# A change to a kernel

A Trainium2 kernel in raw Bass. Each change is traced through the code before it is run; then its result is given, and at the end why.

## The inputs

From the reference program:

~~~python
D_MODEL = 1024
BATCH = 1
SEQ = 512
DEPTH = 2
N_A_LAYERS = DEPTH // 2
N_B_LAYERS = DEPTH - N_A_LAYERS
D_FF = 4 * D_MODEL
NORM_EPS = 1e-6
NEG = -1e30
DIFF_HEAD_DIM = 64
DIFF_HEADS = D_MODEL // (2 * DIFF_HEAD_DIM)
Q_BLOCK = 128
REL_BUCKETS = 32
REL_MAX_DIST = 128
REL_HEADS = 2 * DIFF_HEADS
NSA_HEAD_DIM = 64
NSA_HEADS = D_MODEL // NSA_HEAD_DIM
NSA_KV_HEADS = 4
NSA_GROUP = NSA_HEADS // NSA_KV_HEADS
CMP_LEN = 32
CMP_STRIDE = 16
CMP_HIDDEN = 256
SLC_LEN = 64
SLC_TOPK = 16
SLC_FORCED_LOCAL = 2
FORCE_BONUS = 1e4
WINDOW = 512
NSA_Q_BLOCK = 32
NSA_IN_COLS = NSA_HEADS * NSA_HEAD_DIM + 3 * NSA_HEADS
KV_COLS = 6 * NSA_KV_HEADS * NSA_HEAD_DIM
N_A = DEPTH // 2
N_B = DEPTH - N_A
PLE_DIM = 256
EPS = 1e-6
ROPE_THETA = 10000.0
A_HEADS = 4
A_DQK = 128
A_DV = 256
A_QK = A_HEADS * A_DQK
A_VW = A_HEADS * A_DV
A_CONV = 4
A_CHUNK = 64
A_COLS = 2 * A_QK + 3 * A_VW + 2 * A_HEADS
B_KV_HEADS = 4
B_HD = 128
DILATED_GROUPS = ((128, 1), (512, 4), (2048, 16))
def setup_inputs(seed=0):
    out = dict(first_inputs(seed))
    for name, value in second_inputs(seed + 1).items():
        if name != "x":
            out[name + "_2"] = value
    return out
def setup_inputs(seed=0):
    import zlib
    import numpy as np
    out = dict(_drawn_inputs(seed))
    spreads = {}
    factors = {'attn_norm': 5.327,
     'mlp_norm': 2.79,
     'a_subln': 6.844,
     'kv_ada_b': 6.995,
     'kv_norm': 8.0,
     'cmp_pos': 4.37,
     'final_norm': 2.691,
     'norm_kv_2': 4.522,
     'knorm_2': 8.0,
     'norm_b_2': 4.578,
     'qnorm_b_2': 8.0,
     'ple_norm_2': 5.075}
    for name, (base, spread) in spreads.items():
        noise = np.random.default_rng([zlib.crc32(name.encode()), seed]).standard_normal(out[name].shape)
        drawn = base * np.exp(spread * noise) if base else spread * noise
        out[name] = __import__('jax').numpy.asarray(drawn.astype(out[name].dtype))
    for name, factor in factors.items():
        out[name] = (out[name] * factor).astype(out[name].dtype)
    return out
~~~

## The kernel

This version passes the check below. Parts that the changes do not touch are left out, as marked.

~~~python
import math
from contextlib import ExitStack
import numpy as np
import concourse.bass as bass
from concourse import mybir
F32 = mybir.dt.float32
F32R = mybir.dt.float32r
ALU = mybir.AluOpType
ACT = mybir.ActivationFunctionType
AX = mybir.AxisListType
P = 128
T = 512
D = 1024
KC = D // P
# ... lines 15 to 24 left out
LAM_INIT = 0.8 - 0.6 * math.exp(-0.3 * 0)
# ... lines 26 to 39 left out
COLS = [("attn_norm", 16), ("mlp_norm", 16), ("kv_norm", 8), ("final_norm", 8), ("ada_b", 112), ("norm_a", 8),
        ("norm_kv", 8), ("norm_b", 8), ("ple_norm", 16), ("hnorm", 8), ("conv", 32), ("subln", 1),
# ... lines 42 to 86 left out
def lay_out(i):
# ... lines 88 to 112 left out
    parts = {
# ... lines 114 to 116 left out
        "conv": i["conv_a_2"][0], "subln": i["a_subln"], "knorm": i["knorm_2"], "knorm_s": swapped(i["knorm_2"]),
# ... lines 118 to 135 left out
def place(nc, ctx):
# ... lines 137 to 174 left out
    s("one", [P, 4])
# ... lines 176 to 195 left out
    s("cc", [P, 4, 4])
    s("ssq", [P, 32])
    t("lamb", [P, 4, HD], "misc", 11 * K)
# ... lines 199 to 270 left out
def program(nc, d, out):
    ctx = ExitStack()
    with ctx:
        sb = place(nc, ctx)
        x, hH, hL, raw, wH, wL, tmp, rstd = (sb[n] for n in ("x", "hH", "hL", "raw", "wH", "wL", "tmp", "rstd"))
        cols, mods, ident, one = sb["cols"], sb["mods"], sb["ident"], sb["one"]
        bank = ctx.enter_context(nc.psum_tensor("bank", [P, 8, T], F32))
        fscr = nc.dram_tensor("bias_rows", (HEADS, 640), F32, kind="Internal").ap()
        sems = {}
        def sem(name):
            if name not in sems:
                sems[name] = ctx.enter_context(nc.semaphore(name))
            return sems[name]
        raw_in = [sem(f"raw_in{i}") for i in range(2)]
        w_hi, w_lo = sem("w_hi"), sem("w_lo")
        half_used = sem("half_used")
        acc_free = [sem(f"acc_free{i}") for i in range(2)]
        ada_in = [sem(f"ada_in{i}") for i in range(2)]
        ada_used = sem("ada_used")
        par_in, x_in = sem("par_in"), sem("x_in")
        sq_done, stat_mm, ln_done, rstd_done = sem("sq_done"), sem("stat_mm"), sem("ln_done"), sem("rstd_done")
        tmp_done, hf_done, h_hi, h_lo = sem("tmp_done"), sem("hf_done"), sem("h_hi"), sem("h_lo")
        ready = sem("ready")
        silu_e, cb_ready = sem("silu_e"), sem("cb_ready")
        mod_ready = sem("mod_ready")
        f_mm, f_row, f_out, bt_in, bt_mm, bt_out = (
            sem("f_mm"), sem("f_row"), sem("f_out"), sem("bt_in"), sem("bt_mm"), sem("bt_out"))
        lam_s, lam_e, lam_ready = sem("lam_s"), sem("lam_e"), sem("lam_ready")
        out_done = sem("out_done")
        def col(name, c=0):
            return cols[:, COL0[name] + c:COL0[name] + c + 1]
        def mod(c):
            return mods[:, c:c + 1]
        def hi(act, n):
            act.wait_ge(raw_in[n % 2], 16 * (n // 2 + 1))
            if n >= 2:
                act.wait_ge(half_used, n - 1)
            act.activation(wH[:, n % 2, :], raw[:, n % 2, :], ACT.Copy).then_inc(w_hi, 1)
        def lo(dve, n):
            dve.wait_ge(w_hi, n + 1)
            dve.tensor_tensor(wL[:, n % 2, :], raw[:, n % 2, :], wH[:, n % 2, :].bitcast(F32),
                              ALU.subtract).then_inc(w_lo, 1)
        def acc_wait(pe, a):
            if a >= 2:
                pe.wait_ge(acc_free[a % 2], 4 * (a // 2))
        def evac(eng, a, m):
            return bank[:, 4 * (a % 2) + m, :], acc_free[a % 2]
        def three(pe, o, l, r, start, stop):
            pe.matmul(o, l[0], r[0], start=start, stop=False)
            pe.matmul(o, l[0], r[1], start=False, stop=False)
            return pe.matmul(o, l[1], r[0], start=False, stop=stop)
        def wpart(s, k, c0, n, width=512):
            a = k * width + c0
            return wH[:, s, a:a + n], wL[:, s, a:a + n]
        def tile_mm(pe, a, n0, xs=None, tok=False, hbase=None, between=None):
            xh, xl = xs or (hH, hL)
            acc_wait(pe, a)
            for j in range(2):
                pe.wait_ge(w_lo, n0 + j + 1)
                s = (n0 + j) % 2
                for kk in range(4):
                    k = 4 * j + kk
                    if hbase is not None:
                        pe.wait_ge(h_lo, hbase + k + 1)
                    for m in range(4):
                        o = bank[:, 4 * (a % 2) + m, :]
                        if tok:
                            l = (xh[:, k, m * P:(m + 1) * P], xl[:, k, m * P:(m + 1) * P])
                            r = wpart(s, kk, 0, 512)
                        else:
                            l, r = wpart(s, kk, m * P, P), (xh[:, k, :], xl[:, k, :])
                        last = three(pe, o, l, r, k == 0, k == KC - 1)
                last.then_inc(half_used, 1)
                if j == 0 and between:
                    between()
        def stats_act(act, s, xwait, next_a, chunks=range(KC)):
            for c in chunks:
                q = KC * s + c
                xwait(act, c)
                if c >= 3:
                    act.wait_ge(stat_mm, q - 2)
                act.activation(tmp[:, c % 3, :], x[:, c, :], ACT.Square).then_inc(sq_done, 1)
            if c < KC - 1:
                return
            act.wait_ge(stat_mm, KC * s + KC)
            act.activation(rstd[:, :], bank[:, 4 * (next_a % 2), :], ACT.Ln, bias=one[:, 1:2]).then_inc(ln_done, 1)
            act.wait_ge(ln_done, s + 1)
            act.activation(rstd[:, :], rstd[:, :], ACT.Exp, scale=-0.5).then_inc(rstd_done, 1)
# ... lines 359 to 365 stand in the diff
                          start=(c == 0), stop=(c == KC - 1)).then_inc(stat_mm, 1)
        def apply_dve(dve, p, s):
            def product(c):
                dve.tensor_tensor(tmp[:, c % 3, :], x[:, c, :], rstd[:, :], ALU.mult).then_inc(tmp_done, 1)
            def rest(c):
                dve.wait_ge(h_hi, KC * p + c + 1)
                dve.tensor_tensor(hL[:, c, :], tmp[:, c % 3, :], hH[:, c, :].bitcast(F32),
                                  ALU.subtract).then_inc(h_lo, 1)
            dve.wait_ge(rstd_done, s + 1)
            product(0)
            product(1)
            for c in range(KC):
                if c + 2 < KC:
                    if c >= 1:
                        dve.wait_ge(h_lo, KC * p + c)
                    product(c + 2)
                rest(c)
        def apply_act(act, p, scale, shift, free=None):
            for c in range(KC):
                q = KC * p + c
                act.wait_ge(tmp_done, q + 1)
                b = shift(c) if shift else 0.0
                act.activation(tmp[:, c % 3, :], tmp[:, c % 3, :], ACT.Identity, bias=b,
                               scale=scale(c)).then_inc(hf_done, 1)
                act.wait_ge(hf_done, q + 1)
                if c == 0 and free:
                    free(act)
                act.activation(hH[:, c, :], tmp[:, c % 3, :], ACT.Copy).then_inc(h_hi, 1)
        EARLY, LATE = range(4), range(4, KC)
        def xw_loaded(eng, c):
            eng.wait_ge(x_in, 16)
        def xw_evac(a0):
            def w(eng, c):
                a = a0 + c // 4
                eng.wait_ge(acc_free[a % 2], 4 * (a // 2) + c % 4 + 1)
            return w
        def residual_dve(dve, a, c0, gate):
            for m in range(4):
                o, freed = evac(dve, a, m)
                if gate is None:
                    dve.tensor_tensor(x[:, c0 + m, :], o, x[:, c0 + m, :], ALU.add).then_inc(freed, 1)
                    continue
                dve.scalar_tensor_tensor(out=x[:, c0 + m, :], in0=o, scalar=gate(c0 + m), in1=x[:, c0 + m, :],
                                         op0=ALU.mult, op1=ALU.add).then_inc(freed, 1)
        def ada_sum(dve, slot, dst):
            return dve.tensor_tensor_reduce(slot, slot, sb["cb"][:, :], 1.0, 0.0, ALU.mult, ALU.add, dst)
        def ada_dve(dve, k, dst=None):
            j = k - ADA_FIRST
            dve.wait_ge(ada_in[j % 2], 16 * (j // 2 + 1))
            ada_sum(dve, sb["adab"][:, j % 2, :], mod(k) if dst is None else dst).then_inc(ada_used, 1)
        def ada_load(sp, k):
            j = k - ADA_FIRST
            if j >= 2:
                sp.wait_ge(ada_used, j - 1)
            sp.dma_start(sb["adab"][:, j % 2, :], d["ada"][k]).then_inc(ada_in[j % 2], 16)
        def load_half(sp, n):
            if n >= N_HALF:
                return
            if n >= 2:
                sp.wait_ge(w_lo, n - 1)
            sp.dma_start(raw[:, n % 2, :], d["wts"][n]).then_inc(raw_in[n % 2], 16)
        block = ctx.enter_context(nc.Block())
        A_TILE = {"a_in": 0, "a_out": 6, "mlp0": 8, "kv": 24, "b_in": 27, "b_out": 29, "mlp1": 31, "m_in": 47,
                  "m_out": 55, "ple0g": 57, "ple0p": 59, "kv2": 61, "d_in": 63, "d_out": 67, "ple1g": 69, "ple1p": 71}
        s_mm, s_max, p_exp, p_ratio, p_mix, t_mm, t_out, o_mm, o_out, o_sq = (sem(n) for n in (
            "s_mm", "s_max", "p_exp", "p_ratio", "p_mix", "t_mm", "t_out", "o_mm", "o_out", "o_sq"))
        r_ln, r_exp, o_norm, p_inv = (sem(n) for n in ("r_ln", "r_exp", "o_norm", "p_inv"))
        y_t, y_hi, y_lo = (sem(n) for n in ("y_t", "y_hi", "y_lo"))
        qT, kT, vA, sA, ptA, oA = (sb[n] for n in ("qT", "kT", "vA", "sA", "ptA", "oA"))
        pA = [sb["pA0"], sb["pA1"]]
        nm, rs, cc, ssq = sb["nm"], sb["rs"], sb["cc"], sb["ssq"]
        PAIRS = NT * A_H
        def pslot(u, w):
            return pA[(u // 2) % 2][:, u % 2, 0:w]
        def diff_pe(pe):
            pe.wait_ge(acc_free[1], 4 * 3)
            pe.wait_ge(acc_free[0], 4 * 3)
            def scores(v):
                i, h = divmod(v, A_H)
                w = (i + 1) * P
# ... lines 446 to 489 left out
        def diff_dve(dve):
            dve.wait_ge(bt_out, HEADS)
            dve.wait_ge(lam_ready, 2)
            def bias_max(v):
                i, h = divmod(v, A_H)
                w = (i + 1) * P
                for m in range(2):
# ... lines 497 to 500 left out
                    dve.tensor_tensor_reduce(sA[:, m, 0:w], bank[:, u % 3, 0:w],
                                             sb['bt'][:, 2 * h + m, T - w:T], -SCALE, BIG, ALU.add, ALU.min,
                                             nm[:, u:u + 1]).then_inc(s_max, 1)
            def mix(v):
# ... lines 505 to 507 left out
                c = cc[:, v % 4, :]
# ... lines 509 to 512 left out
                dve.scalar_tensor_tensor(out=c[:, 3:4], in0=rs[:, 2 * v:2 * v + 1], scalar=one[:, 2:3],
                                         in1=c[:, 1:2], op0=ALU.mult, op1=ALU.mult).then_inc(p_ratio, 1)
                dve.wait_ge(p_ratio, v + 1)
                dve.scalar_tensor_tensor(out=pslot(2 * v, w), in0=pslot(2 * v + 1, w), scalar=c[:, 3:4],
                                         in1=pslot(2 * v, w), op0=ALU.mult, op1=ALU.add).then_inc(p_mix, 1)
# ... lines 518 to 523 left out
            def tail(i, r):
                dve.wait_ge(y_hi, 2 * i + r + 1)
                dve.scalar_tensor_tensor(
                    out=hL[:, 4 * r:4 * r + 4, i * P:(i + 1) * P],
                    in0=bank[:, 7, :].rearrange("p (h q) -> p h q", h=4), scalar=one[:, 3:4],
                    in1=hH[:, 4 * r:4 * r + 4, i * P:(i + 1) * P].bitcast(F32),
                    op0=ALU.mult, op1=ALU.subtract).then_inc(y_lo, 1)
# ... lines 531 to 542 left out
        def diff_act(act):
# ... lines 544 to 556 left out
            def copy_o(v):
# ... lines 558 to 563 left out
                act.activation(oA[:, i % 2, h, :], o, ACT.Copy, scale=cc[:, v % 4, 0:1]).then_inc(o_out, 1)
                act.wait_ge(o_out, v + 1)
                act.activation(o, o, ACT.Square, scale=cc[:, v % 4, 0:1],
                               accum_out=ssq[:, v:v + 1]).then_inc(o_sq, 1)
            def rstds(i):
                r = ssq[:, i * A_H:(i + 1) * A_H]
                act.wait_ge(o_sq, A_H * (i + 1))
                act.activation(r, r, ACT.Ln, bias=one[:, 1:2], scale=1.0 / P).then_inc(r_ln, 1)
                act.wait_ge(r_ln, i + 1)
                act.activation(r, r, ACT.Exp, scale=-0.5).then_inc(r_exp, 1)
            def tail(i, r):
                act.wait_ge(y_t, 2 * i + r + 1)
                act.activation(hH[:, 4 * r:4 * r + 4, i * P:(i + 1) * P],
                               bank[:, 7, :].rearrange("p (h q) -> p h q", h=4), ACT.Copy,
                               scale=one[:, 3:4]).then_inc(y_hi, 1)
# ... lines 579 to 635 left out
        def mlp_dve(dve, layer):
            n0, a0, b0 = HALF0[f"mlp{layer}"], A_TILE[f"mlp{layer}"], 4 * KC * layer
            with dve.Fori(0, 4) as g:
                def lo_ahead(n):
                    dve.wait_ge(w_hi, g * 8 + (n + 1))
                    dve.tensor_tensor(wL[:, n % 2, :], raw[:, n % 2, :], wH[:, n % 2, :].bitcast(F32),
                                      ALU.subtract).then_inc(w_lo, 1)
                for q in range(4):
# ... lines 644 to 650 left out
                    if q < 2:
                        lo_ahead(n0 + 2 * q + 3)
                        for m in range(4):
                            dve.wait_ge(hid_hi, g * 8 + (b0 + 4 * q + m + 1))
                            dve.tensor_tensor(relu[:, m, :], relu[:, m, :], relu[:, m, :], ALU.mult).then_inc(hid_sq, 1)
                        for m in range(4):
                            dve.wait_ge(hid_sq, g * 8 + (b0 + 4 * q + m + 1))
                            dve.tensor_tensor(aL[:, 4 * q + m, :], relu[:, m, :], aH[:, 4 * q + m, :].bitcast(F32),
                                              ALU.subtract).then_inc(hid_lo, 1)
                    else:
                        dve.wait_ge(half_used, g * 8 + (n0 + 2 * q + 2))
                        residual_dve(dve, a0 + q, 4 * (q - 2), lambda c: mod(48 * layer + 40 + c))
                        lo_ahead(n0 + 2 * q + 3)
                if layer == 0:
                    dve.wait_ge(ada_used, g * 16 + 48)
                    dve.tensor_tensor(mods[:, bass.ds(g * 16 + 48, 16)], sb["mstage"][:, :],
                                      cols[:, bass.ds(g * 16 + (COL0["ada_b"] + 48), 16)], ALU.add).then_inc(mst, 1)
        def mlp_sp(sp, layer):
            n0 = HALF0[f"mlp{layer}"]
            with sp.Fori(0, 4) as g:
                for nn in range(8):
                    n = n0 + nn + 2
                    sp.wait_ge(w_lo, g * 8 + (n - 1))
                    sp.dma_start(raw[:, n % 2, :], d["wts"][bass.ds(g * 8 + n, 1)].rearrange("o p n -> (o p) n"))\
                        .then_inc(raw_in[n % 2], 16)
                    if layer == 0:
                        for r in range(2):
                            c = 2 * nn + r
                            sp.wait_ge(ada_used, g * 16 + (32 + c - 1))
                            sp.dma_start(sb["adab"][:, c % 2, :],
                                         d["ada"][bass.ds(g * 16 + (48 + c), 1)].rearrange("o p n -> (o p) n"))\
                                .then_inc(ada_in[c % 2], 16)
        def mod_cols(dve, c0, n, step):
            dve.tensor_tensor(mods[:, c0:c0 + n], mods[:, c0:c0 + n], cols[:, COL0["ada_b"] + c0:COL0["ada_b"] + c0 + n],
                              ALU.add).then_inc(mod_ready, 1)
            dve.wait_ge(mod_ready, step + 1)
        def mod_scale(dve, c0, gain):
            g = COL0[gain[0]] + gain[1]
            dve.scalar_tensor_tensor(out=mods[:, c0:c0 + KC], in0=mods[:, c0:c0 + KC], scalar=1.0,
                                     in1=cols[:, g:g + KC], op0=ALU.add, op1=ALU.mult).then_inc(mod_ready, 1)
        csave = nc.dram_tensor("silu_row", (1, D), F32, kind="Internal").ap()
        par2_in = sem("par2_in")
        c_saved, cb_back = sem("c_saved"), sem("cb_back")
        ada_h = [sem(f"ada_h{i}") for i in range(4)]
        ada_pre = sem("ada_pre")
        def sp_first(sp):
            sp.dma_start(sb["cb"][:, :], d["c"].to_broadcast([P, D])).then_inc(cb_back, 16)
            sp.dma_start(x[:, :, :], d["x"]).then_inc(x_in, 16)
            for g in range(4):
                sp.dma_start(sb[f"ada{g // 2}"][:, 4 * (g % 2):4 * (g % 2) + 4, :],
                             d["ada"][4 * g:4 * g + 4].rearrange("k p n -> p k n")).then_inc(ada_h[g], 16)
                if g == 3:
                    sp.wait_ge(ada_h[1], 16)
                    load_half(sp, 0)
                    sp.wait_ge(ada_h[2], 16)
                    load_half(sp, 1)
            sp.wait_ge(ada_h[3], 16)
            sp.wait_ge(f_row, 2)
            sp.dma_start(fscr, sb["frow"][:, :]).then_inc(f_out, 16)
            sp.wait_ge(f_out, 16)
            skewed = bass.AP(tensor=fscr.tensor, offset=0, ap=[[1, P], [640, HEADS], [1, T]])
            sp.dma_start(sb["bt"][:, :, :], skewed).then_inc(bt_in, 16)
            sp.wait_ge(cb_ready, 3)
            sp.dma_start(csave, sb["cb"][0:1, :]).then_inc(c_saved, 16)
            for n in range(12):
                load_half(sp, n + 2)
                ada_load(sp, 16 + 2 * n)
                ada_load(sp, 17 + 2 * n)
            sp.wait_ge(c_saved, 16)
            sp.wait_ge(y_lo, 8)
            sp.dma_start(sb["cb"][:, :], csave.to_broadcast([P, D])).then_inc(cb_back, 16)
            for name in ("cw2", "pos", "gw", "cmask"):
                sp.dma_start(sb[name].ap(), d[name]).then_inc(par2_in, 16)
            for n in range(12, 16):
                load_half(sp, n + 2)
                ada_load(sp, 16 + 2 * n)
                ada_load(sp, 17 + 2 * n)
        def act_first(act):
            for name, dst in (("cols", cols[:, :]), ("ident", ident[:, :]), ("oh", sb["oh"][:, :]),
                              ("rel", sb["rb"][0:BUCKETS, :]), ("flip", sb["flip"][:, :]), ("lam", None)):
                if name == "lam":
                    act.dma_start(sb["lamb"][:, :, :], d["lam"].to_broadcast([P, 4, HD])).then_inc(par_in, 16)
                else:
# ... lines 734 to 739 stand in the diff
                act.activation(sb["frow"][:, r * T:r * T + w], bank[0:HEADS, 6 + r, 0:w], ACT.Copy,
# ... lines 741 to 747 stand in the diff
            apply_act(act, 0, lambda c: mod(8 + c), lambda c: mod(c))
            act.wait_ge(f_out, 16)
            act.wait_ge(lam_ready, 2)
            for a in range(6):
                hi(act, 2 * a + 2)
                hi(act, 2 * a + 3)
                act.wait_ge(half_used, 2 * a + 2)
                for m in range(4):
                    o, freed = evac(act, a, m)
                    dst = (qT[:, 4 * a + m, :] if a < 2 else kT[:, 4 * (a - 2) + m, :] if a < 4
                           else vA[:, m, (a - 4) * T:(a - 3) * T])
                    act.activation(dst, o, ACT.Copy).then_inc(freed, 1)
                if a == 3:
                    for h in range(HEADS):
                        act.wait_ge(bt_mm, h + 1)
                        act.activation(sb["bt"][:, h, :], bank[:, h % 4, :], ACT.Copy).then_inc(bt_out, 1)
            diff_act(act)
            hi(act, 14)
            hi(act, 15)
            stats_act(act, 1, xw_evac(6), 8, EARLY)
            hi(act, 16)
            hi(act, 17)
            stats_act(act, 1, xw_evac(6), 8, LATE)
            act.wait_ge(mod_ready, 5)
            apply_act(act, 1, lambda c: mod(32 + c), lambda c: mod(24 + c))
            mlp_act(act, 0)
        def dve_first(dve):
            for dst, value in ((sb["mean"][:, :], 1.0 / D), (one[:, 1:2], EPS), (sb["rb"][32:33, :], NEG),
                               (one[:, 0:1], 0.0)):
                dve.memset(dst, value).then_inc(ready, 1)
            dve.memset(sb["mstage"][:, :], 0.0).then_inc(mst, 1)
            dve.wait_ge(silu_e, 1)
            ce, cb = sb["ce"][:, :], sb["cb"][:, :]
            dve.tensor_scalar(ce, ce, 1.0, None, ALU.add).then_inc(cb_ready, 1)
            dve.wait_ge(cb_ready, 1)
            dve.reciprocal(ce, ce).then_inc(cb_ready, 1)
# ... lines 784 to 801 stand in the diff
                    ada_sum(dve, sb[f"ada{g // 2}"][:, 4 * (g % 2) + k, :], mod(4 * g + k)).then_inc(ada_pre, 1)
            lo(dve, 1)
            dve.wait_ge(ada_pre, 16)
            mod_cols(dve, 0, 16, 0)
            mod_scale(dve, 8, ("attn_norm", 0))
            apply_dve(dve, 0, 0)
            for n in range(12):
                lo(dve, n + 2)
                ada_dve(dve, 16 + 2 * n)
                ada_dve(dve, 17 + 2 * n)
            diff_dve(dve)
            dve.wait_ge(ada_used, 24)
            mod_cols(dve, 16, 24, 2)
            mod_scale(dve, 32, ("mlp_norm", 0))
            dve.wait_ge(cb_back, 32)
            for a in (6, 7):
                lo(dve, 2 * a + 2)
                for k in range(4):
                    ada_dve(dve, 40 + 4 * (a - 6) + k)
                dve.wait_ge(half_used, 2 * a + 2)
                residual_dve(dve, a, 4 * (a - 6), lambda c: mod(16 + c))
                lo(dve, 2 * a + 3)
            dve.wait_ge(ada_used, 32)
            mod_cols(dve, 40, 8, 4)
# ... lines 826 to 836 stand in the diff
                    acc_wait(pe, 4)
                    for h in range(HEADS):
                        if h >= 4:
                            pe.wait_ge(bt_out, h - 3)
                        pe.matmul(bank[:, h % 4, :], sb["flip"][:, :], sb["bt"][:, h, :], start=True, stop=True)\
                            .then_inc(bt_mm, 1)
                    pe.wait_ge(bt_out, HEADS)
                tile_mm(pe, a, 2 * a, tok=a >= 4, hbase=0 if a == 0 else None)
            diff_pe(pe)
            pe.wait_ge(y_lo, 8)
            tile_mm(pe, 6, 12)
            tile_mm(pe, 7, 14, between=lambda: stats_pe(pe, 1, 8, EARLY))
            stats_pe(pe, 1, 8, LATE)
            mlp_pe(pe, 0, 16)
        N_KV, N_C0, N_B0, N_C1, N_B1 = (HALF0[n] for n in ("kv", "cmp0", "b_in0", "cmp1", "b_in1"))
        kv_ev, f_ff, f_lo = sem("kv_ev"), sem("f_ff"), sem("f_lo")
        c_ev, c_sq, c_e, c_y = sem("c_ev"), sem("c_sq"), sem("c_e"), sem("c_y")
        c2_mm, kc_ev, vb_set, vb_ev = sem("c2_mm"), sem("kc_ev"), sem("vb_set"), sem("vb_ev")
        gw_hi, gw_lo, g_mm, g_e, g_ready = sem("gw_hi"), sem("gw_lo"), sem("g_mm"), sem("g_e"), sem("g_ready")
        kv2, kd, vB, gx, gt, gate = (sb[n] for n in ("kv2", "kd", "vB", "gx", "gt", "gate"))
        fH, fL, fF = sb["fH"], sb["fL"], sb["fF"]
        def spread(act, a, dst, shift):
            for m in range(4):
                o, freed = evac(act, a, m)
                s, g = m // 2, 2 * (m % 2)
                for j in range(2):
                    act.activation(dst[0:HD, s, g + j, :], o[j * HD:(j + 1) * HD, :], ACT.Copy).then_inc(kv_ev, 1)
                act.activation(dst[HD:P, s, g, 0:T - shift], o[0:HD, shift:T], ACT.Copy).then_inc(kv_ev, 1)
                act.activation(dst[HD:P, s, g + 1, 0:T - shift], o[HD:P, shift:T], ACT.Copy).then_inc(freed, 1)
        def flat_dve(dve, s):
            src = bass.AP(tensor=kv2[:, :, :, :].tensor, offset=kv2[:, s, 0, 0:1].offset,
                          ap=[kv2[:, :, :, :].ap[0], [2, 16], [T, GRP], [16, NCMP]])
            pos = sb["pos"][:, s, :].rearrange("p (l o q) -> p l o q", o=1, q=1).to_broadcast([P, 16, GRP, NCMP])
            for dst in (fH, fF):
                dve.tensor_tensor(dst[:, :, :].rearrange("p l (g n) -> p l g n", g=GRP), src, pos,
                                  ALU.add).then_inc(f_ff, 1)
            dve.wait_ge(f_ff, 2 * s + 2)
            dve.tensor_tensor(fL[:, :, :], fF[:, :, :], fH[:, :, :].bitcast(F32), ALU.subtract).then_inc(f_lo, 1)
        def cmp_pe(pe, s, n0):
            pe.wait_ge(f_lo, s + 1)
            if s == 0:
                pe.wait_ge(acc_free[0], 4 * 14)
            else:
                pe.wait_ge(c_ev, 2)
            for j in range(2):
                pe.wait_ge(w_lo, n0 + j + 1)
                for kk in range(8):
                    l = 8 * j + kk
                    for m in range(2):
                        last = three(pe, bank[:, m, 0:GRP * NCMP], wpart((n0 + j) % 2, kk, m * P, P, 256),
                                     (fH[:, l, :], fL[:, l, :]), l == 0, l == 15)
                last.then_inc(half_used, 1)
        def gelu_act(act, s, n):
            act.wait_ge(half_used, n)
            act.wait_ge(vb_set, 1)
            for m in range(2):
                act.activation(gx[:, s, m, :].rearrange("p (g n) -> p g n", g=GRP)[:, :, 0:NCMP],
                               bank[:, m, 0:GRP * NCMP].rearrange("p (g n) -> p g n", g=GRP),
                               ACT.Copy).then_inc(c_ev, 1)
            act.wait_ge(c_sq, 4 * s + 4)
            act.activation(gt[:, :, :], gt[:, :, :], ACT.Exp).then_inc(c_e, 1)
        def gelu_dve(dve, s):
            g = gx[:, s, :, :]
            dve.wait_ge(c_ev, 2 * s + 2)
            dve.tensor_tensor(gt[:, :, :], g, g, ALU.mult).then_inc(c_sq, 1)
            dve.wait_ge(c_sq, 4 * s + 1)
            dve.tensor_scalar(gt[:, :, :], gt[:, :, :], 0.044715, 1.0, ALU.mult, ALU.add).then_inc(c_sq, 1)
            dve.wait_ge(c_sq, 4 * s + 2)
            dve.tensor_tensor(gt[:, :, :], gt[:, :, :], g, ALU.mult).then_inc(c_sq, 1)
            dve.wait_ge(c_sq, 4 * s + 3)
            dve.tensor_scalar(gt[:, :, :], gt[:, :, :], -2.0 * math.sqrt(2.0 / math.pi), 80.0, ALU.mult,
                              ALU.min).then_inc(c_sq, 1)
            dve.wait_ge(c_e, s + 1)
            dve.tensor_scalar(gt[:, :, :], gt[:, :, :], 1.0, None, ALU.add).then_inc(c_y, 1)
            dve.wait_ge(c_y, 3 * s + 1)
            dve.reciprocal(gt[:, :, :], gt[:, :, :]).then_inc(c_y, 1)
            dve.wait_ge(c_y, 3 * s + 2)
            dve.tensor_tensor(g, g, gt[:, :, :], ALU.mult).then_inc(c_y, 1)
        def cmp2_pe(pe):
            pe.wait_ge(c_y, 8)
# ... lines 917 to 1039 left out
        def nsa_dve(dve):
            def bias_max(u):
# ... lines 1042 to 1045 left out
                for n, part, c, b, r in parts(u):
                    dve.tensor_tensor_reduce(sB[:, u % 2, part], bank[:, u % 2, part], sb["bt"][:, 4 * g + r, T - w:T],
                                             -SCALE, BIG, ALU.add, ALU.min, nm[:, c:c + 1]).then_inc(n_max, 1)
            def spread4(a):
                return a.rearrange("p (h o) -> p h o", o=1).to_broadcast([P, 4, HD])
            def out_unit(i, g, b):
# ... lines 1052 to 1076 left out
                dve.tensor_tensor(o, o, t, ALU.add).then_inc(n_o, 1)
            tmp3 = sb["ot"][:, :].rearrange("p (h d) -> p h d", h=4)
            def c_mask(i):
# ... lines 1080 to 1083 left out
                for e in range(2):
                    dve.scalar_tensor_tensor(
                        out=s2[:, e], in0=bank[:, 6 + e, 0:256].rearrange("p (h n) -> p h n", n=32), scalar=SCALE,
                        in1=cmask[:, i, 0:32].rearrange("p (o n) -> p o n", o=1).to_broadcast([P, 8, 32]),
                        op0=ALU.mult, op1=ALU.add).then_inc(x_s, 1)
# ... lines 1089 to 1091 left out
                dve.tensor_tensor(sc[:, :, :], sc[:, :, :],
                                  cx[:, 0, :].rearrange("p (h o) -> p h o", o=1).to_broadcast([P, HEADS, 32]),
                                  ALU.subtract).then_inc(x_sub, 1)
            def c_norm(i):
                dve.wait_ge(x_exp, i + 1)
                dve.tensor_reduce(cx[:, 1, :], sc[:, :, :], AX.X, ALU.add).then_inc(x_sum, 1)
# ... lines 1098 to 1105 left out
            def tail(i):
                for r in range(2):
                    dve.wait_ge(y_hi, 8 + 2 * i + r + 1)
                    dve.tensor_tensor(hL[:, 4 * r:4 * r + 4, i * P:(i + 1) * P],
                                      bank[:, 6 + r, :].rearrange("p (h q) -> p h q", h=4),
                                      hH[:, 4 * r:4 * r + 4, i * P:(i + 1) * P].bitcast(F32),
                                      ALU.subtract).then_inc(y_lo, 1)
# ... lines 1113 to 1176 left out
        def act_second(act):
            stats_act(act, 2, xw_evac(22), 24)
# ... lines 1179 to 1218 left out
            for a in (29, 30):
# ... lines 1220 to 1222 left out
                stats_act(act, 3, xw_evac(29), 31, EARLY if a == 29 else LATE)
            apply_act(act, 4, lambda c: mod(80 + c), lambda c: mod(72 + c))
            mlp_act(act, 1)
            stats_act(act, 4, xw_evac(45), 47)
        def dve_second(dve):
# ... lines 1228 to 1258 left out
            dve.tensor_tensor(sb["gwL"][:, :, :], sb["gw"][:, :, :], sb["gwH"][:, :, :].bitcast(F32),
                              ALU.subtract).then_inc(gw_lo, 1)
# ... lines 1261 to 1269 left out
            dve.tensor_scalar(gate[:, :, :, :], gate[:, :, :, :], 1.0, None, ALU.add).then_inc(g_ready, 1)
# ... lines 1271 to 1283 left out
            for c in range(KC):
                dve.scalar_tensor_tensor(out=x[:, c, :], in0=x[:, c, :], scalar=col("final_norm", c), in1=rstd[:, :],
                                         op0=ALU.mult, op1=ALU.mult).then_inc(f_norm, 1)
        f_norm, par3_in = sem("f_norm"), sem("par3_in")
        def pe_second(pe):
            stats_pe(pe, 2, 24)
# ... lines 1290 to 1309 left out
            tile_mm(pe, 30, HALF0["b_out"] + 2, between=lambda: stats_pe(pe, 3, 31, EARLY))
            stats_pe(pe, 3, 31, LATE)
            mlp_pe(pe, 1, 40)
            stats_pe(pe, 4, 47)
# ... lines 1314 to 1345 left out
        def m_gates_dve(dve):
# ... lines 1347 to 1353 left out
            dve.scalar_tensor_tensor(out=r[1], in0=r[1], scalar=0.0, in1=r[2], op0=ALU.min, op1=ALU.subtract)\
                .then_inc(r_dve, 1)
            dve.wait_ge(r_dve, 4)
            dve.tensor_tensor_scan(r[1], r[1], r[3], 0.0, ALU.add, ALU.add).then_inc(r_dve, 1)
            dve.wait_ge(r_dve, 5)
            dve.tensor_tensor(r[0], r[0], r[1], ALU.subtract).then_inc(r_dve, 1)
# ... lines 1360 to 1362 left out
            dve.tensor_tensor(r[3], r[1], r[2], ALU.add).then_inc(r_dve, 1)
# ... lines 1364 to 1400 left out
        def conv_dve(dve, a):
            for m in range(4):
# ... lines 1403 to 1405 left out
                for n, j in enumerate((3, 2, 1, 0)):
                    tap = col("conv", 8 * j + c)
# ... lines 1408 to 1410 left out
                    else:
                        dve.wait_ge(cv, 4 * c + n)
                        dve.scalar_tensor_tensor(out=y, in0=src, scalar=tap, in1=y, op0=ALU.mult, op1=ALU.add)\
# ... lines 1414 to 1460 left out
        def m_core_act(act):
            for h in range(M_H + 2):
# ... lines 1463 to 1473 left out
                if 1 <= h <= M_H:
# ... lines 1475 to 1482 left out
                    act.activation(r, r, ACT.Ln, bias=one[:, 1:2], scale=1.0 / 256).then_inc(l_r, 1)
                    act.wait_ge(l_r, 2 * g + 1)
                    act.activation(r, r, ACT.Exp, scale=-0.5).then_inc(l_r, 1)
                if h >= 2:
                    g = h - 2
                    for e in range(2):
                        act.wait_ge(l_t, 2 * g + e + 1)
                        act.activation(hH[:, 2 * g + e, :], bank[:, 4 + e, :], ACT.Copy,
                                       scale=col("hnorm", 2 * g + e)).then_inc(y_hi, 1)
        def m_core_dve(dve):
            dve.wait_ge(par3_in, 32)
            for h in range(M_H):
                dve.wait_ge(rb_ev, h + 1)
                dve.tensor_tensor(negD[:, h, :, :], negM[:, h, :].rearrange("p (t q) -> p t q", t=NT),
                                  sb["mmask"][:, :].rearrange("p (o q) -> p o q", o=1).to_broadcast([P, NT, P]),
                                  ALU.add).then_inc(l_nd, 1)
            for h in range(M_H + 2):
# ... lines 1500 to 1531 left out
                if h >= 2:
                    g = h - 2
                    for e in range(2):
                        c = 2 * g + e
                        dve.wait_ge(y_hi, 16 + c + 1)
                        dve.scalar_tensor_tensor(out=hL[:, c, :], in0=bank[:, 4 + e, :], scalar=col("hnorm", c),
                                                 in1=hH[:, c, :].bitcast(F32), op0=ALU.mult, op1=ALU.subtract)\
# ... lines 1539 to 1557 left out
        def ple_dve(dve, l, a, n):
            dve.wait_ge(p_hi, l + 1)
            dve.tensor_tensor(pL[:, :, :], pF[:, :, :], pH[:, :, :].bitcast(F32), ALU.subtract).then_inc(p_lo, 1)
# ... lines 1561 to 1569 left out
            for t in range(2):
# ... lines 1571 to 1574 left out
                for m in range(4):
                    c = 4 * t + m
                    dve.wait_ge(acc_free[(a + 2 + t) % 2], 4 * ((a + 2 + t) // 2) + m + 1)
                    dve.tensor_tensor(x[:, c, :], x[:, c, :], sg[:, c, :], ALU.add).then_inc(ple_x, 1)
# ... lines 1579 to 1599 left out
        def act_third(act):
            act.wait_ge(par3_in, 32)
            act.activation(sb["gmH"][:, :, :], sb["gm"][:, :, :], ACT.Copy).then_inc(gm_hi, 1)
            stats_act(act, 5, lambda e, c: e.wait_ge(f_norm, c + 1), 47)
            apply_act(act, 5, lambda c: col("norm_a", c), None)
# ... lines 1605 to 1634 left out
            for a in (55, 56):
# ... lines 1636 to 1638 left out
                stats_act(act, 6, xw_evac(55), 57, EARLY if a == 55 else LATE)
            apply_act(act, 6, lambda c: col("ple_norm", c), None)
            ple_act(act, 0, 57, N_G0)
        def dve_third(dve):
            dve.wait_ge(gm_hi, 1)
            dve.tensor_tensor(sb["gmL"][:, :, :], sb["gm"][:, :, :], sb["gmH"][:, :, :].bitcast(F32),
                              ALU.subtract).then_inc(gm_lo, 1)
# ... lines 1646 to 1678 left out
        def pe_third(pe):
            stats_pe(pe, 5, 47)
# ... lines 1681 to 1691 left out
            tile_mm(pe, 56, N_MO + 2, between=lambda: stats_pe(pe, 6, 57, EARLY))
            stats_pe(pe, 6, 57, LATE)
# ... lines 1694 to 1727 left out
        def head_rstd(act, a, e):
# ... lines 1729 to 1731 left out
            act.activation(hr[:, e % 2, :], bank[:, 4 * (a % 2) + e % 4, :], ACT.Ln, bias=one[:, 1:2],
# ... lines 1733 to 1742 left out
        def head_dve(dve, t):
            tab = sb["rpK"] if t == 0 else sb["rpQ"]
            for m in range(4):
# ... lines 1746 to 1752 left out
                dve.tensor_tensor(rw[:, m, :], rw[:, m, :], sw[:, m, :], ALU.add).then_inc(hn_y, 1)
# ... lines 1754 to 1821 left out
        def d_dve(dve):
            def mask_max(u):
# ... lines 1824 to 1829 left out
                dve.tensor_tensor_reduce(sD[:, u % 2, 0:w], bank[:, u % 2, 0:w], m, -MK, BIG, ALU.add, ALU.min,
# ... lines 1831 to 1845 left out
            ops = [
                (m, q[0], q[1], ALU.min), (m, m, q[2], ALU.min),
                (q[0], m, q[0], ALU.subtract), (q[1], m, q[1], ALU.subtract), (q[2], m, q[2], ALU.subtract),
# ... lines 1849 to 1855 left out
            for o, a, b, op in [(r[0], r[0], q[0], ALU.mult), (r[1], r[1], q[1], ALU.mult), (r[2], r[2], q[2], ALU.mult),
                                (z, r[0], r[1], ALU.add), (z, z, r[2], ALU.add)]:
# ... lines 1858 to 1864 left out
            for h in range(D_H):
# ... lines 1866 to 1874 left out
                for n, (a, op) in enumerate(((qD[:, 4 + h, :], ALU.add), (qD[:, 8 + h, :], ALU.add),
# ... lines 1876 to 1879 left out
                dve.tensor_tensor(hL[:, h, :], y, hH[:, h, :].bitcast(F32), ALU.subtract).then_inc(y_lo, 1)
# ... lines 1881 to 1931 left out
        def act_fourth(act):
# ... lines 1933 to 1936 left out
            stats_act(act, 7, lambda e, c: e.wait_ge(ple_x, c + 1), 61)
            apply_act(act, 7, lambda c: col("norm_kv", c), None)
# ... lines 1939 to 1945 left out
            apply_act(act, 8, lambda c: col("norm_b", c), None)
# ... lines 1947 to 1966 left out
            stats_act(act, 8, xw_evac(67), 69)
            apply_act(act, 9, lambda c: col("ple_norm", 8 + c), None)
            ple_act(act, 1, 69, N_G1)
        def dve_fourth(dve):
            dve.wait_ge(par3_in, 64)
            for tab, g in (("rpK", "knorm"), ("rpQ", "qnorm")):
                for j in range(2):
                    dve.tensor_scalar(sb[tab][:, j, :], sb["rope"][:, j, :], col(g + "_s" * j), None, ALU.mult)\
# ... lines 1975 to 2004 left out
        def pe_fourth(pe):
            stats_pe(pe, 7, 61)
# ... lines 2007 to 2027 left out
            stats_pe(pe, 8, 69)
# ... lines 2029 to 2066 left out
~~~

## The check

Each version is built for the chip and then run in the instruction-level simulator with its race detector on. The run must end, and the outputs must be finite and agree with the reference within bounds. A version can fail by a data race, a semaphore race, a deadlock, NaN or inf, wrong values, a read of memory that it has not written, or a refusal by the build. The simulator fills memory that was never written with NaN and refuses most reads of bytes that still belong to an earlier tile.

## Change 1, to the kernel above

~~~diff
--- before.py
+++ after.py
@@ -359,7 +359,7 @@
         def stats_pe(pe, s, next_a, chunks=range(KC)):
             acc_wait(pe, next_a)
             if s == 0:
-                pe.wait_ge(ready, 1)
+                pe.wait_ge(ready, 4)
             for c in chunks:
                 pe.wait_ge(sq_done, KC * s + c + 1)
                 pe.matmul(bank[:, 4 * (next_a % 2), :], sb["mean"][:, :], tmp[:, c % 3, :],
@@ -734,6 +734,7 @@
                     act.dma_start(dst, d[name]).then_inc(par_in, 16)
             act.wait_ge(cb_back, 16)
             act.activation(sb["ce"][:, :], sb["cb"][:, :], ACT.Exp, scale=-1.0).then_inc(silu_e, 1)
+            stats_act(act, 0, xw_loaded, 0)
             for r in range(2):
                 act.wait_ge(f_mm, r + 1)
                 w = (T, P)[r]
@@ -741,7 +742,6 @@
                                scale=1.0 / SCALE).then_inc(f_row, 1)
             act.wait_ge(lam_s, 2)
             act.activation(cc[:, 0, 2:4], cc[:, 0, 0:2], ACT.Exp).then_inc(lam_e, 1)
-            stats_act(act, 0, xw_loaded, 0)
             hi(act, 0)
             hi(act, 1)
             act.wait_ge(mod_ready, 2)
@@ -784,18 +784,18 @@
             dve.wait_ge(cb_ready, 2)
             dve.tensor_tensor(cb, cb, ce, ALU.mult).then_inc(cb_ready, 1)
             dve.wait_ge(cb_ready, 3)
-            dve.wait_ge(par_in, 96)
-            for r in range(2):
-                l = sb["lamb"]
-                dve.tensor_tensor_reduce(l[:, 2 * r, :], l[:, 2 * r, :], l[:, 2 * r + 1, :], 1.0, 0.0,
-                                         ALU.mult, ALU.add, cc[:, 0, r:r + 1]).then_inc(lam_s, 1)
-            dve.wait_ge(lam_e, 1)
-            dve.tensor_tensor(one[:, 2:3], cc[:, 0, 3:4], cc[:, 0, 2:3], ALU.subtract).then_inc(lam_s, 1)
-            dve.wait_ge(lam_s, 3)
-            dve.tensor_scalar(one[:, 2:3], one[:, 2:3], -LAM_INIT, None, ALU.add).then_inc(lam_ready, 1)
-            dve.tensor_scalar(one[:, 3:4], col("subln"), 1.0 - LAM_INIT, None, ALU.mult).then_inc(lam_ready, 1)
             for g in range(4):
                 if g == 3:
+                    dve.wait_ge(par_in, 96)
+                    for r in range(2):
+                        l = sb["lamb"]
+                        dve.tensor_tensor_reduce(l[:, 2 * r, :], l[:, 2 * r, :], l[:, 2 * r + 1, :], 1.0, 0.0,
+                                                 ALU.mult, ALU.add, cc[:, 0, r:r + 1]).then_inc(lam_s, 1)
+                    dve.wait_ge(lam_e, 1)
+                    dve.tensor_tensor(one[:, 2:3], cc[:, 0, 3:4], cc[:, 0, 2:3], ALU.subtract).then_inc(lam_s, 1)
+                    dve.wait_ge(lam_s, 3)
+                    dve.tensor_scalar(one[:, 2:3], one[:, 2:3], -LAM_INIT, None, ALU.add).then_inc(lam_ready, 1)
+                    dve.tensor_scalar(one[:, 3:4], col("subln"), 1.0 - LAM_INIT, None, ALU.mult).then_inc(lam_ready, 1)
                     lo(dve, 0)
                 dve.wait_ge(ada_h[g], 16)
                 for k in range(4):
@@ -826,11 +826,11 @@
             apply_dve(dve, 1, 1)
             mlp_dve(dve, 0)
         def pe_first(pe):
+            stats_pe(pe, 0, 0)
             pe.wait_ge(ready, 4)
             pe.wait_ge(par_in, 96)
             pe.matmul(bank[0:HEADS, 6, :], sb["rb"][:, :], sb["oh"][:, 0:T], start=True, stop=True).then_inc(f_mm, 1)
             pe.matmul(bank[0:HEADS, 7, 0:P], sb["rb"][:, :], sb["oh"][:, T:640], start=True, stop=True).then_inc(f_mm, 1)
-            stats_pe(pe, 0, 0)
             for a in range(6):
                 if a == 4:
                     pe.wait_ge(bt_in, 16)
~~~

### Trace

1. Hunks in order.
- `stats_pe`, s=0: `ready` wait goes from 1 to 4. Touches the `mean` and `one` memsets.
- `act_first`: `stats_act(act, 0, xw_loaded, 0)` moves ahead of the two `frow` copies and the lambda `Exp`. Touches `tmp`, `x`, `rstd`, bank 0, `sq_done`, `stat_mm`, `ln_done`, `rstd_done`.
- `dve_first`: the lambda block moves from before the `ada` loop to inside `if g == 3`. Touches `lamb`, `cc[:, 0, :]`, `one[:, 2:4]`, `par_in`, `lam_s`, `lam_e`, `lam_ready`.
- `pe_first`: `stats_pe(pe, 0, 0)` moves ahead of the bucket matmuls. Touches banks 0, 6 and 7, `f_mm`.

2. `ready`. The increments come from four VectorE memsets, in the order `mean`, `one[:, 1:2]`, `rb[32:33]`, `one[:, 0:1]`, one each. No wait precedes them, so 4 is reached. At 4, `mean` and EPS are both written, whatever the completion order. ScalarE never waits on `ready` itself, yet its `Ln` reads `bias=one[:, 1:2]`. The path is: memset, `ready` 4, PE matmul, `stat_mm` 8, ScalarE wait, `Ln`. With the old value of 1 and PE's new order, EPS would not have been covered; 4 covers it.

3. Stats by hand on s=0. ScalarE waits `x_in` 16, and the sync engine issues that DMA second, ungated. For c=0,1,2 the squares go to `tmp` slots 0,1,2. At c=3 (q=3) the wait is `stat_mm` 1, so matmul 0 has read slot 0. At c=7 the wait is `stat_mm` 5, so matmul 4 has read slot 1 before it is rewritten. PE at c waits `sq_done` c+1; the last matmul makes `stat_mm` 8. `Ln` reads bank 0, `ln_done` 1, then `Exp`, `rstd_done` 1. `acc_wait(pe, 0)` waits for nothing, and no earlier instruction uses bank 0.

4. Does moving PE and ScalarE together form a cycle? PE now needs squares before the bucket matmuls, and ScalarE issues all the squares before `act.wait_ge(f_mm, r + 1)`. Both sides agree: squares, stats, bucket matmuls, copies. The squares follow `Exp` into `ce`, which needs only `cb_back` 16, the sync engine's first DMA. PE's `par_in` 96 comes from six DMAs issued by ScalarE at its head, 6 × 16 = 96. No cycle there.

5. The lambda block on VectorE. Before it: `cb_ready` 3, then g=0,1,2, waiting `ada_h[0]`, `ada_h[1]`, `ada_h[2]`. Those loads, and that of g=3, are issued without any wait between them; the sync engine first waits after issuing group 3. So VectorE reaches g=3, gets `par_in` 96, and raises `lam_s` to 2. ScalarE, after the `frow` copies, waits `lam_s` 2, runs `Exp` on `cc[:, 0, 0:2]` and raises `lam_e`. VectorE continues to `lam_s` 3 and `lam_ready` 2. Only then does `lo(dve, 0)` wait `w_hi` 1, from `hi(act, 0)`, which follows `lam_e` on ScalarE. Had the block followed `lo` it would have been a cycle; it precedes it.

6. Could the sync engine withhold something? It waits `ada_h[1]`, loads half 0, waits `ada_h[2]`, loads half 1, waits `ada_h[3]`, then `f_row` 2. `raw_in` is therefore supplied before the `f_row` wait, and `f_row` depends on PE and ScalarE only. `cb_ready` 3 was raised already. The chain ends.

7. Removed orders: banks 6 and 7. Formerly the copies out of banks 6 and 7 preceded stats; now they follow `rstd_done`. Tile a=0 writes banks 0–3 only. Tile a=1 writes banks 4–7. Is it held behind the copies? `tile_mm(pe, 1, 2)` waits `w_lo` 3, from `lo(dve, 2)`, which waits `w_hi` 3, from `hi(act, 2)`. That instruction stands after `act.wait_ge(f_out, 16)`, and `f_out` is raised by the DMA issued after `f_row` 2. Copies finish before the DMA, and so before PE overwrites; the order rests on semaphores rather than issue order.

8. Bank conflicts. While ScalarE reads bank 0 in `Ln`, PE may write bank 6 or 7; different banks. While ScalarE copies bank 6, PE may write bank 7; again different. The Trainium skill's PSUM page treats the hazard as per bank × quadrant, so these are free. Bank 0 next gets a write at tile a=0, k=0, held by `h_lo` 1, which stands after `rstd_done`.

9. `tmp` reuse by `apply_dve(dve, 0, 0)`: it waits `rstd_done` 1, which implies `stat_mm` 8, so PE has read every slot. `rstd` is written and released by the same semaphore. `cols` readers: `mod_cols` and `col("subln")` come after the moved `par_in` 96 wait, and nothing in g=0..2 reads `cols`. `ada_sum` there reads `cb` (after `cb_ready` 3) and the loaded slots.

10. Lambda consumers. `act.wait_ge(lam_ready, 2)` and `dve.wait_ge(lam_ready, 2)` remain before `diff_act` and `diff_dve`. `cc[:, 0, :]` is next used in the diff stage. The in-place `one[:, 2:3]` update has its `lam_s` 3 wait. All operands, engines and shapes are unchanged, so legality is not altered.

11. Shared storage. Formerly the squares followed `f_mm` 2 and `lam_s` 2, hence followed VectorE's last read of `ce`, the `lamb` reads and PE's reads of `oh` and `rb`. Now `tmp` and `rstd` can be written while those are live. If any shared bytes with `tmp` or `rstd`, this would be a race. The printed placement shows only `lamb` in region "misc" at 11·K; the others are left out. Nothing printed shows such an overlap; this stays the residual doubt.
For `lamb` itself, the stretch it now survives contains sums into `ada0`, `ada1` and `mods`, plus squares. The `ada` DMAs are not gated on lambda in the old order either, so an overlap with those buffers would already have been unordered.

12. Weighing. Counts agree, no cycle forms, and the banks are guarded. The riskiest new access is PE's tile a=1 overwriting banks 6 and 7 after the delayed `frow` copies; `act.wait_ge(f_out, 16)` ahead of `hi(act, 2)` closes it. The EPS read is closed by `pe.wait_ge(ready, 4)`. The unseen placement leaves a possible data race as the only rival. The forecast is a pass.

Verdict before the run: it passes the check (chance of passing: 79 in 100).

### Result

The version passed the check.

## Why change 1 passed

A near version failed with a data race:

~~~text
RaceCondition: Single-core race (core 0)
READ(one_61) without proper synchronization with prior op WRITE(one_61) which is DVE instruction #2, but this READ is only synchronized with DVE instructions through #1.
Prior Instruction I-3475 : DVE Memset out=[dt.float32@one_61_set+1:[[4, 128], [1, 1]]] mode=Const constant=897988541  update:S[ready]++1
Current Instruction I-758 : ACT Activation wait:S[stat_mm]>=8 out=[dt.float32@rstd_56_set:[[512, 128], [1, 512]]] in=[dt.float32@bank_set:[[4096, 128], [1, 512]], dt.float32@one_61_set+1:[[4, 128], [1, 1]], 1, 0] func=ActivationFunctionType.Ln  update:S[ln_done]++1
  Fil
~~~

From that version to this one:

~~~diff
--- before.py
+++ after.py
@@ -360,5 +360,5 @@
             acc_wait(pe, next_a)
             if s == 0:
-                pe.wait_ge(ready, 1)
+                pe.wait_ge(ready, 4)
             for c in chunks:
                 pe.wait_ge(sq_done, KC * s + c + 1)
~~~

The easiest place to break was ScalarE's `Ln` in `stats_act`, which reads `bias=one[:, 1:2]` with no wait on `ready`. In the new order its only link to VectorE's memsets runs through PE: `stat_mm` 8, then PE's wait on `ready`.

The passing kernel before the change was protected because `pe_first` ran `pe.wait_ge(ready, 4)` ahead of `stats_pe(pe, 0, 0)`. Once `stats_pe` moves in front, and `stats_act` moves ahead of ScalarE's waits on `f_mm` and `lam_s`, that wait comes too late to cover the statistics matmuls, and the wait inside `stats_pe` is the only link left.

The near version kept `pe.wait_ge(ready, 1)` there. That covers the `mean` memset only. The EPS memset into `one[:, 1:2]` is the second increment. The message names exactly this pair: DVE Memset on `one_61_set+1` as "DVE instruction #2", and the `Ln` with `wait:S[stat_mm]>=8`, synchronized "through #1".

With `pe.wait_ge(ready, 4)` all four memsets precede the first matmul, and so `stat_mm` 8 and the `Ln`. The rule comes from the code and the message: where a semaphore chain is a read's only link to the write, the read is ordered only as far as the count that chain waited for. The other moves keep their waits: the lambda block still precedes `lo(dve, 0)`, and `hi(act, 2)` still follows `f_out` 16.

The trace in hindsight. The forecast was right. Step 2 decided it: it followed memset, `ready` 4, matmul, `stat_mm` 8, `Ln`, and stated that 1 would not cover EPS, which the near version's run confirms. Recounts hold: `stat_mm` waits of 1 at c=3 and 5 at c=7, `par_in` 6 × 16 = 96, and `w_lo` 3 for tile a=1 through `w_hi` 3. Step 6 is too narrow where it says that `f_row` depends on PE and ScalarE only: the chain also needs VectorE's memsets (`ready` 4) and the `cb_back`, `x_in` and `par_in` DMAs. No wait stands ahead of any of these, so its conclusion holds. Step 11 rested on the left-out placement lines, as it said; the pass settles that doubt for the simulator: no race was reported over bytes shared with `tmp` or `rstd`. On a chip, not run.

To carry over. When a consumer block moves ahead of a wait on the same queue, list every operand that relied on that wait, including those another engine reads through the chain, and check that the block's own wait count reaches each writer's increment.
